# A change to a kernel

A Trainium2 kernel in raw Bass. Each change is traced through the code before it is run; then its result is given, and at the end why.

## The inputs

From the reference program:

~~~python
D_MODEL = 2048
BATCH = 1
SEQ = 256
DEPTH = 2
RET_HEADS = 4
RET_HEAD_DIM = D_MODEL // 8
RET_V_DIM = D_MODEL // 8
RET_W = RET_HEADS * RET_HEAD_DIM
RET_VW = RET_HEADS * RET_V_DIM
RET_CHUNK = 128
ROPE_BASE = 10000.0
LRU_W = D_MODEL // 2
LRU_BLOCKS = 8
LRU_BW = LRU_W // LRU_BLOCKS
LRU_CONV = 4
LRU_C = 8.0
MOBA_HEADS = 16
MOBA_HEAD_DIM = D_MODEL // MOBA_HEADS
MOBA_W = MOBA_HEADS * MOBA_HEAD_DIM
MOBA_BLOCK = 256
MOBA_TOPK = 3
MOBA_QCHUNK = 32
REL_BUCKETS = 32
REL_MAX_DIST = 128
D_FF = 11 * D_MODEL // 4
FFN_CONV = 3
EPS = 1e-6
EV_IN = 3 * RET_W + RET_VW + 2 * LRU_W
EV_CAT = RET_VW + LRU_W
OD_IN = 3 * MOBA_W
kernel_name = "hybrid_retention_rglru_moba_convffn"
_drawn_inputs = setup_inputs
def setup_inputs(seed: int = 0) -> dict:
    key = jax.random.key(seed)
    ks = jax.random.split(key, 24)
    ne = (DEPTH + 1) // 2
    no = DEPTH // 2
    f32 = jnp.float32
    def nrm(k, shape, fan):
        return jax.random.normal(k, shape, f32) * (fan ** -0.5)
    def gain(k, shape):
        return 1.0 + 0.02 * jax.random.normal(k, shape, f32)
    def small(k, shape):
        return 0.01 * jax.random.normal(k, shape, f32)
    u = jax.random.uniform(ks[11], (ne, LRU_W), f32, minval=0.9, maxval=0.999)
    p = u ** (1.0 / LRU_C)
    lam = jnp.log(p) - jnp.log1p(-p)
    return {
        "x": jax.random.normal(ks[0], (BATCH, SEQ, D_MODEL), f32),
        "norm_mix": gain(ks[1], (DEPTH, D_MODEL)),
        "norm_ffn": gain(ks[2], (DEPTH, D_MODEL)),
        "ev_w_in": nrm(ks[3], (ne, D_MODEL, EV_IN), D_MODEL),
        "ret_norm": gain(ks[4], (ne, RET_VW)),
        "lru_conv_w": nrm(ks[5], (ne, LRU_CONV, LRU_W), LRU_CONV),
        "lru_conv_b": small(ks[6], (ne, LRU_W)),
        "lru_w_a": nrm(ks[7], (ne, LRU_BLOCKS, LRU_BW, LRU_BW), LRU_BW),
        "lru_b_a": small(ks[8], (ne, LRU_W)),
        "lru_w_i": nrm(ks[9], (ne, LRU_BLOCKS, LRU_BW, LRU_BW), LRU_BW),
        "lru_b_i": small(ks[10], (ne, LRU_W)),
        "lru_lambda": lam,
        "ev_w_out": nrm(ks[12], (ne, EV_CAT, D_MODEL), EV_CAT),
        "od_w_in": nrm(ks[13], (no, D_MODEL, OD_IN), D_MODEL),
        "q_norm": gain(ks[14], (no, MOBA_HEAD_DIM)),
        "k_norm": gain(ks[15], (no, MOBA_HEAD_DIM)),
        "od_w_out": nrm(ks[16], (no, MOBA_W, D_MODEL), MOBA_W),
        "rel_bias": 0.1 * jax.random.normal(ks[17], (REL_BUCKETS, MOBA_HEADS), f32),
        "ffn_w_up": nrm(ks[18], (DEPTH, D_MODEL, 2 * D_FF), D_MODEL),
        "ffn_conv_w": nrm(ks[19], (DEPTH, FFN_CONV, 2 * D_FF), FFN_CONV),
        "ffn_conv_b": small(ks[20], (DEPTH, 2 * D_FF)),
        "ffn_w_down": nrm(ks[21], (DEPTH, D_FF, D_MODEL), D_FF),
    }
def setup_inputs(seed=0):
    import zlib
    import numpy as np
    out = dict(_drawn_inputs(seed))
    spreads = {}
    factors = {'norm_ffn': 2.71,
     'ret_norm': 6.013,
     'lru_conv_b': 2.689,
     'lru_b_a': 64.0,
     'lru_b_i': 54.247,
     'q_norm': 8.0,
     'k_norm': 8.0,
     'rel_bias': 26.333,
     'ffn_conv_b': 5.542}
    for name, (base, spread) in spreads.items():
        noise = np.random.default_rng([zlib.crc32(name.encode()), seed]).standard_normal(out[name].shape)
        drawn = base * np.exp(spread * noise) if base else spread * noise
        out[name] = __import__('jax').numpy.asarray(drawn.astype(out[name].dtype))
    for name, factor in factors.items():
        out[name] = (out[name] * factor).astype(out[name].dtype)
    return out
~~~

## The kernel

This version passes the check below. Parts that the changes do not touch are left out, as marked.

~~~python
import numpy as np
import concourse.bass as bass
from concourse import mybir
F32, F32R = mybir.dt.float32, mybir.dt.float32r
ALU, ACT, AX = mybir.AluOpType, mybir.ActivationFunctionType, mybir.AxisListType
P = 128
D = 2048
S = 256
KT = D // P
D_FF = 11 * D // 4
FT = D_FF // P
NB = 512
BT = NB // P
CT = 2
RING = 4
WARM = 14
LINE = 512
KC = KT // CT
FC = FT // CT
DOWN_HEAD, DOWN_TURNS, DOWN_TAIL = range(3 * RING), (3, FC // RING), range(FC // RING * RING, FC)
PAIRS = D_FF // NB
SQ = 32
QUADS = P // SQ
OUTB = D // NB
ROWS = OUTB - 1
MOVED_QK = 3
EPS = 1e-6
RET_HEADS, RET_DIM = 4, 256
LRU_TAPS, FFN_TAPS = 4, 3
HEADS, HEAD_DIM = 16, 128
REL_BUCKETS, REL_MAX_DIST = 32, 128
MASKED = -1e30
LOG1P_TERMS = 10
PARAM_FIELDS = [("gain", 4 * KT), ("ret_norm", 8), ("lru_conv_w", LRU_TAPS * 8), ("lru_conv_b", 8),
                ("lru_b_a", 8), ("lru_b_i", 8), ("lru_lambda", 8), ("q_norm", 1), ("k_norm", 1),
                ("ffn_conv_w", 2 * FFN_TAPS * 2 * FT), ("ffn_conv_b", 2 * 2 * FT)]
PARAM_AT = {}
N_PARAMS = 0
# ... lines 39 to 41 left out
EVEN_BLOCKS = [("xl", 0, 4096), ("xl", 1, 4608), ("gl", 0, 5120), ("gl", 1, 5632),
               ("q", 0, 0), ("k", 0, 1024), ("v", 0, 2048), ("g", 0, 3072),
               ("q", 1, 512), ("k", 1, 1536), ("v", 1, 2560), ("g", 1, 3584)]
ODD_BLOCKS = [(kind, i, at * D + i * NB) for i in range(4) for at, kind in enumerate("qkv")]
INB = len(EVEN_BLOCKS)
MOVED_IN = (2, 3, 4, 5, 7, 8)
EVEN_BANKS = [0, 4, 0, 2, 0, 2, 4, 0, 4, 0, 4, 0]
ODD_BANKS = [0, 6, 2] + [4, 6, 0] * 3
FREED_BY = [None, None, 0, 0, 2, 3, 1, 4, 6, 7, 8, 9]
OUT_BANKS = ((4, 0, 2, 4), (0, 4, 0, 4))
RET_SCORE_BANK, RET_OUT_BANK = (2, 6), (6, 4)
ATT_BANK = (0, 0, 0, 4)
LAYER_BLOCKS = INB + OUTB + 2 * PAIRS + OUTB
LAYER_TURNS = (INB * KC + OUTB * KC + 2 * PAIRS * KC + OUTB * FC) // RING
CROSSED_IN = sum(kind != "v" and b not in MOVED_IN for b, (kind, _, _) in enumerate(EVEN_BLOCKS))
class Phase:
    def __init__(self, layer):
        self.layer = layer
        self.n_in = layer * LAYER_BLOCKS
        self.n_out = self.n_in + INB
        self.n_up = self.n_out + OUTB
        self.n_down = self.n_up + 2 * PAIRS
        self.q_in = layer * LAYER_TURNS
        self.q_out = self.q_in + INB * KC // RING
        self.q_up = self.q_out + OUTB * KC // RING
        self.q_down = self.q_up + 2 * PAIRS * KC // RING
        self.m_in = layer * (len(MOVED_IN) + 2 * ROWS + 2 * PAIRS)
        self.m_out = self.m_in + (2 * MOVED_QK if layer else len(MOVED_IN))
        self.m_up = self.m_out + ROWS
        self.m_down = self.m_up + 2 * PAIRS
        self.cross_in = layer * (CROSSED_IN + 2)
        self.cross_out = self.cross_in + (0 if layer else CROSSED_IN)
        self.cross_up = self.cross_out + 1
        self.cross_down = self.cross_up
        self.normed_in = layer * (10 + 2 * PAIRS)
        self.normed_up = self.normed_in + (0 if layer else 10)
class Steps:
    def __init__(self, eng, sem):
        self.eng, self.sem, self.base, self.n = eng, sem, 0, 0
    def __call__(self, instruction):
        self.n += 1
        instruction.then_inc(self.sem, 1)
    def sync(self):
        self.eng.wait_ge(self.sem, self.base + self.n)
def spread(ap, n):
    return bass.AP(ap.tensor, ap.offset, [ap.ap[0], [0, n], ap.ap[1]])
def build(nc, x_t, params, w_gates, rope, decay, rel_bias, buckets, identity,
          w_in0, w_out0, w_up0, w_down0, w_in1, w_out1, w_up1, w_down1, out_t):
    w_in, w_out = (w_in0, w_in1), (w_out0, w_out1)
    w_up, w_down = (w_up0, w_up1), (w_down0, w_down1)
    phases = (Phase(0), Phase(1))
    at = [(nc.sbuf_base + LINE - 1) // LINE * LINE]
    def place(name, shape, dtype=F32, offset=None):
        size = int(np.prod(shape[1:])) * 4
        if offset is None:
            offset = at[0]
            at[0] += (size + 31) // 32 * 32
        return nc.alloc_sbuf_tensor_at(name, shape, dtype, offset=offset), offset
# ... lines 100 to 110 left out
    buf_v, _ = place("buf_v", [P, BT, S], F32, buf_v_at)
    ident, _ = place("ident", [P, P])
    ones, _ = place("ones", [P, P])
    ones_r, _ = place("ones_r", [P, P], F32R)
    sumsq, _ = place("sumsq", [P, S])
    rstd, _ = place("rstd", [P, S + 2])
# ... lines 117 to 122 left out
    stat_y, stat_v, stat_sum = hf[:, 0:S + 2], hf[:, 260:260 + S + 2], h[:, 3, :]
    ws = [act_at + 16 * 2 * S * 4]
    def work(name, shape, offset=None):
        if offset is None:
            offset = ws[0]
            ws[0] += int(np.prod(shape[1:])) * 4
            assert ws[0] <= act_at + FT * 2 * S * 4, name
        return place(name, shape, F32, offset)
# ... lines 131 to 158 left out
    bias_line = nc.dram_tensor("bias_line", (HEADS, 3 * P), F32, kind="Internal").ap()
    turn_line = nc.dram_tensor("turn_line", (P, QUADS, NB // QUADS * 2), F32, kind="Internal").ap()
    ps = nc.alloc_psum_tensor("ps", [P, 8, NB], F32)
    def sem(name):
        return nc.alloc_semaphore(name)
    landed = [sem(f"landed{s}") for s in range(RING)]
    hi_ready, lo_ready, chunk_used = sem("hi_ready"), sem("lo_ready"), sem("chunk_used")
    cross_copied, acc_drained, normed = sem("cross_copied"), sem("acc_drained"), sem("normed")
    first_loaded, gain_loaded = sem("first_loaded"), sem("gain_loaded")
    tile_landed, tile_hi, tile_lo, tail_done = sem("tile_landed"), sem("tile_hi"), sem("tile_lo"), sem("tail_done")
    x_loaded = [sem(f"x_loaded{j}") for j in range(4)]
    const_loaded, bias_tables_loaded, work_loaded = sem("const_loaded"), sem("bias_tables_loaded"), sem("work_loaded")
    consts_set, pads_set = sem("consts_set"), sem("pads_set")
    first_hi, first_lo, xs_hi, xs_lo = sem("first_hi"), sem("first_lo"), sem("xs_hi"), sem("xs_lo")
    squared, ss_added, ss_ready = sem("squared"), sem("ss_added"), sem("ss_ready")
    stat_summed, stat_read, stat_rsq, rstd_ready = sem("stat_summed"), sem("stat_read"), sem("stat_rsq"), sem("rstd_ready")
    dve_step, act_step = sem("dve_step"), sem("act_step")
    put_out, moved, added = sem("put_out"), sem("moved"), sem("added")
    tap_first, conv_done, gelu_done = sem("tap_first"), sem("conv_done"), sem("gelu_done")
    prod_ready, act_hi, act_lo = sem("prod_ready"), sem("act_hi"), sem("act_lo")
    lam_abs, lam_exp, lru_c_ready = sem("lam_abs"), sem("lam_exp"), sem("lru_c_ready")
    line_done, line_copied, line_stored = sem("line_done"), sem("line_copied"), sem("line_stored")
    bias_loaded = sem("bias_loaded")
    xc_first, xc_ready = sem("xc_first"), sem("xc_ready")
    gelu_gl = sem("gelu_gl")
    gates_done, gates_read, lru_tanh, lru_sqrt = sem("gates_done"), sem("gates_read"), sem("lru_tanh"), sem("lru_sqrt")
    mix_prod, mix_hi, mix_lo = sem("mix_prod"), sem("mix_hi"), sem("mix_lo")
    rot_ready, gate_silu = sem("rot_ready"), sem("gate_silu")
    ret_scored, ret_s_ready, ret_out = sem("ret_scored"), sem("ret_s_ready"), sem("ret_out")
    ret_squared, ret_copied, ret_summed, ret_rsq, ret_stat_read = (
        sem("ret_squared"), sem("ret_copied"), sem("ret_summed"), sem("ret_rsq"), sem("ret_stat_read"))
    ret_sq_hi, ret_split = sem("ret_sq_hi"), sem("ret_split")
    ones_rounded = sem("ones_rounded")
    qk_flipped = sem("qk_flipped")
# ... lines 193 to 200 left out
    X_ORDER = (3, 0, 1, 2)
# ... lines 202 to 209 left out
    h_tiles = h_quads.rearrange("p i (k n) -> p i k n", k=BT)
    def x_seq(ap):
        return ap.rearrange("p (i t r) -> p t i r", t=2, r=SQ)
    def xs_seq(ap):
        return ap.rearrange("p (t i r) -> p t i r", t=2, r=SQ)
    def by_quad(ap):
        return ap.rearrange("p (i n) -> p i n", i=QUADS)
    def param(name, k=0):
        c = PARAM_AT[name] + k
        return par[:, c:c + 1]
    def tiles(bank, n=4):
        return ps[:, bank:bank + (n + 1) // 2, :].rearrange("p b (u s) -> p (b u) s", s=S)[:, 0:n, :]
    qk_raw = [buf[:, :, :].rearrange("p (t u) s -> p t (u s)", t=2) for buf in (buf_g, buf_v)]
    qk_sum, qk_mean, qk_root, qk_tmp = (qk_small[:, k, :] for k in range(4))
    def chunk_end(q, c):
        return RING * q + c + 1
    MIX_ORDER = ([4, 5, 6, 7, 0, 1, 2, 3], list(range(KC)))
# ... lines 227 to 229 left out
    def _(sp):
        def load(w, q, c, cols, rows):
            s = c % RING
            turn = q + c // RING
            if not (isinstance(turn, int) and turn == 0):
                sp.wait_ge(lo_ready, RING * (turn - 1) + s + 1)
            src = w[bass.ds(rows * (CT * P), CT * P), cols].rearrange("(t p) n -> p t n", p=P)
            sp.dma_start(raw[:, s, :, :], src).then_inc(landed[s], 16)
        def put(n):
            sp.wait_ge(acc_drained, n + 1)
            write_quads()
        def put_x(k):
            sp.wait_ge(x_flipped, k + 1)
            write_quads()
        def put_qk(k):
            sp.wait_ge(qk_flipped, k + 1)
            write_quads()
        def write_quads():
            for i in range(QUADS):
                dst = turn_line[:, i, :].rearrange("(g c) n -> c g n", g=QUADS)
                sp.dma_start(dst, flip_quads[i * SQ:(i + 1) * SQ, :, :]).then_inc(put_out, 16)
        def fetch(k):
            sp.wait_ge(put_out, 16 * QUADS * (k + 1))
            sp.dma_start(h_quads[:, :, :], turn_line[:, :, :]).then_inc(moved, 16)
        for ph in phases:
            l = ph.layer
# ... lines 256 to 332 left out
    def _(pool):
        nc.gpsimd.memset(ones[:, :], 1.0).then_inc(consts_set, 1)
        pool.wait_ge(consts_set, 1)
        nc.gpsimd.memset(rel_ext[REL_BUCKETS:REL_BUCKETS + 1, :], MASKED).then_inc(consts_set, 1)
        pool.dma_start(rel_ext[0:REL_BUCKETS, :], rel_bias).then_inc(bias_tables_loaded, 16)
        pool.dma_start(bucket_t[0:REL_BUCKETS + 1, :], buckets).then_inc(bias_tables_loaded, 16)
        pool.wait_ge(chunk_used, KC - 1)
        pool.dma_start(gates_w[:, :, :, :], w_gates).then_inc(work_loaded, 16)
        pool.dma_start(rope_t[:, :, :], rope).then_inc(work_loaded, 16)
# ... lines 342 to 345 left out
        pool.wait_ge(line_stored, 16)
        pool.wait_ge(chunk_used, RING * LAYER_TURNS)
        hankel = bass.AP(bias_line.tensor, 0, [[1, P], [3 * P, HEADS], [1, S]])
        pool.dma_start(bias[:, :, :], hankel).then_inc(bias_loaded, 16)
# ... lines 350 to 354 left out
    def _(eng):
        act_f = nc.scalar.activation
        step = Steps(eng, act_step)
# ... lines 358 to 360 left out
        eng.wait_ge(consts_set, 1)
        act_f(ones_r[:, :], ones[:, :], ACT.Copy).then_inc(ones_rounded, 1)
        def split(q, c):
            s, turn = c % RING, q + c // RING
            eng.wait_ge(landed[s], 16 * (turn + 1))
            if not (isinstance(turn, int) and turn == 0):
                eng.wait_ge(chunk_used, RING * (turn - 1) + s + 1)
            act_f(w_hi[:, s, :, :], raw[:, s, :, :], ACT.Copy).then_inc(hi_ready, 1)
        def copy_cross(n, used, group):
            eng.wait_ge(chunk_used, used)
            if not (isinstance(n, int) and n == 0):
                eng.wait_ge(acc_drained, n)
            act_f(cross[:, :, :], ps[:, 4 * group:4 * group + 4, S:2 * S], ACT.Copy).then_inc(cross_copied, 1)
        def split_x(j, norm):
            for t in range(j * BT, (j + 1) * BT):
                to, x = xs[:, t, 0, :], x_res[:, t, :]
                if norm % 2:
                    to, x = xs_seq(to), x_seq(x)
                ins = act_f(to, x, ACT.Copy, scale=param("gain", norm * KT + t))
            ins.then_inc(xs_hi, 1)
            square_x(j, norm)
        def square_x(j, norm):
            eng.wait_ge(ss_added, 3 * norm + max(j - 1, 0))
            dst = buf_g if j else buf_v
            act_f(dst[:, :, :], x_res[:, j * BT:(j + 1) * BT, :], ACT.Square).then_inc(squared, 1)
        def split_x_pair(c):
            for t in range(CT * c, CT * (c + 1)):
                ins = act_f(xs[:, t, 0, :], x_res[:, t, :], ACT.Copy, scale=param("gain", t))
            ins.then_inc(first_hi, 1)
        def residual(stage, j, n, used, group, norm):
            if stage == 2:
                copy_cross(n, used, group)
            if stage == 3:
                eng.wait_ge(acc_drained, n + 1)
                split_x(j, norm)
        def residual_rows(stage, j, norm, added_to):
            if stage == 8:
                eng.wait_ge(added, added_to + j + 1)
                split_x(j, norm)
        def x_copy(k):
            eng.wait_ge(moved, 16 * (phases[1].m_down + k + 1))
            for t in range(2):
                to = x_nat[:, X_ORDER[k], t, :].rearrange("p (k g c) -> p k g c", k=BT, g=QUADS)
                act_f(to, h_by_tile[:, t], ACT.Copy).then_inc(x_natural, 1)
        def stats(norm):
            eng.wait_ge(stat_read, norm + 1)
            act_f(stat_y, stat_v, ACT.Abs_reciprocal_sqrt).then_inc(stat_rsq, 1)
        def mlp_post(stage, ph, half, j):
            k = ph.layer * 2 * PAIRS + 2 * j + half
            pad = pad_v if half else pad_g
            if stage == 8:
                eng.wait_ge(normed, ph.normed_up + 2 * j + half + 1)
                for t in range(BT):
                    w = conv_at(ph.layer, FFN_TAPS - 1, half, j, t)
                    b = conv_b_at(ph.layer, half, j, t)
                    ins = act_f(by_quad(pad[:, t, 0:S]), h_tiles[:, :, t, :], ACT.Identity, scale=w, bias=b)
                ins.then_inc(tap_first, 1)
            if stage == 11 and half == 0:
                eng.wait_ge(conv_done, k + 1)
                act_f(pad_g[:, :, 0:S], pad_g[:, :, 0:S], ACT.Gelu_apprx_tanh).then_inc(gelu_done, 1)
            if stage == 12 and half == 1:
                g = ph.layer * PAIRS + j
                eng.wait_ge(prod_ready, g + 1)
                act_f(act[:, bass.ds(j * BT, BT), 0, :], pad_v[:, :, 0:S], ACT.Copy).then_inc(act_hi, 1)
        def conv_at(layer, tap, half, j, t):
            base = PARAM_AT["ffn_conv_w"] + (layer * FFN_TAPS + tap) * 2 * FT + half * FT + t
            return par[:, bass.ds(base + j * BT, 1)]
        def conv_b_at(layer, half, j, t):
            base = PARAM_AT["ffn_conv_b"] + layer * 2 * FT + half * FT + t
            return par[:, bass.ds(base + j * BT, 1)]
        def lru_conv_first(half):
            eng.wait_ge(normed, half + 1)
            for t in range(BT):
                k = half * BT + t
                ins = act_f(xc[:, k, :], h[:, t, :], ACT.Identity, scale=param("lru_conv_w", (LRU_TAPS - 1) * 8 + k),
                            bias=param("lru_conv_b", k))
            ins.then_inc(xc_first, 1)
# ... lines 438 to 453 left out
        def lru_root(half):
            eng.wait_ge(lru_tanh, half + 1)
            act_f(buf_g[:, :, :], lru_t[:, :, :], ACT.Sqrt, scale=-1.0).then_inc(lru_sqrt, 1)
        def mix_split(k, first_tile, src):
            eng.wait_ge(mix_prod, k + 1)
            if k == 0:
                eng.wait_ge(line_stored, 16)
            act_f(act[:, first_tile:first_tile + BT, 0, :], src, ACT.Copy).then_inc(mix_hi, 1)
        def gelu_branch(half):
            eng.wait_ge(normed, 3 + half)
            for t in range(2):
                to = gl_gelu[:, half * BT:(half + 1) * BT, t * P:(t + 1) * P].rearrange("p k (i r) -> p k i r", r=SQ)
                ins = act_f(to, h_rows[:, t], ACT.Gelu_apprx_tanh)
            ins.then_inc(gelu_gl, 1)
        def silu_gate(grp):
            eng.wait_ge(normed, (7, 10)[grp])
            if grp:
                act_f(ret_gate[:, :, :], h[:, :, :], ACT.Silu).then_inc(gate_silu, 1)
            else:
                for t in range(2):
                    to = ret_gate[:, :, t * P:(t + 1) * P].rearrange("p k (i r) -> p k i r", r=SQ)
                    ins = act_f(to, h_rows[:, t], ACT.Silu)
                ins.then_inc(gate_silu, 1)
        def ret_square(grp):
            eng.wait_ge(ret_out, grp + 1)
            act_f(ret_sq[:, :, :], tiles(RET_OUT_BANK[grp]), ACT.Square).then_inc(ret_squared, 1)
            eng.wait_ge(ret_squared, grp + 1)
            act_f(sq_hi[:, :, :], ret_sq[:, :, :], ACT.Copy).then_inc(ret_sq_hi, 1)
        def ret_rsqrt(grp):
            eng.wait_ge(ret_stat_read, grp + 1)
            act_f(buf_g[:, 0:2, :], buf_g[:, 2:4, :], ACT.Abs_reciprocal_sqrt).then_inc(ret_rsq, 1)
        def qk_square(i, is_k):
            eng.wait_ge(acc_drained, phases[1].n_in + 3 * i + is_k + 1)
            for t in range(2):
                for a in range(BT):
                    k = BT * t + a
                    ins = act_f(att_sq[:, a, t * P:(t + 1) * P], qk_raw[is_k][:, t, a * P:(a + 1) * P], ACT.Square,
                                accum_out=qk_sum[:, k:k + 1])
            ins.then_inc(qk_squared, 1)
        def qk_rsqrt(i, is_k):
            eng.wait_ge(qk_stat_read, 2 * i + is_k + 1)
            act_f(qk_root, qk_mean, ACT.Abs_reciprocal_sqrt).then_inc(qk_rsq, 1)
        def qk_copy_moved(i, is_k):
            eng.wait_ge(moved, 16 * (phases[1].m_in + 2 * i + is_k + 1))
            for t in range(2):
                to = (ak if is_k else aq)[:, i % 2, :, t * P:(t + 1) * P].rearrange("p k (i r) -> p k i r", r=SQ)
                ins = act_f(to, h_rows[:, t], ACT.Copy, scale=param("k_norm" if is_k else "q_norm"))
            ins.then_inc(qk_ready, 1)
        def qk_copy(i, is_k):
            eng.wait_ge(qk_turned, 2 * (i - MOVED_QK) + is_k + 1)
            act_f((ak if is_k else aq)[:, i % 2, :, :], tiles(ODD_BANKS[3 * i + is_k]), ACT.Copy,
                  scale=param("k_norm" if is_k else "q_norm")).then_inc(qk_ready, 1)
        def exps(i, heads):
            eng.wait_ge(negmax_ready, i + 1)
            for b in heads:
                for r, part in enumerate((slice(0, P), slice(P, 3 * P))):
                    k = 2 * b + r
                    ins = act_f(probs[:, b, part], probs[:, b, part], ACT.Exp, bias=small[:, 1, k:k + 1],
                                accum_out=small[:, 2, k:k + 1])
            ins.then_inc(exp_done, 1)
        def copy_turned(i):
            eng.wait_ge(turned, i + 1)
            act_f(probs_t[:, :, :], ps[:, ATT_BANK[i]:ATT_BANK[i] + BT, 0:3 * P], ACT.Copy).then_inc(turned_copied, 1)
        def att_split(i):
            eng.wait_ge(pv_done, i + 1)
            act_f(act[:, i * BT:(i + 1) * BT, 0, :], tiles(ATT_BANK[i]), ACT.Copy).then_inc(mix_hi, 1)
        def even_post(b, stage):
            ph = phases[0]
# ... lines 522 to 566 left out
        for ph in phases:
            l = ph.layer
            post = odd_post if l else even_post
            for b in range(INB):
                if (l, b) == (0, 1):
                    eng.wait_ge(const_loaded, 16)
                for c in range(KC):
                    if (l, b, c) == (0, 0, 0):
# ... lines 575 to 577 left out
                        eng.wait_ge(tile_landed, 16)
                        act_f(w_hi[:, 0, 0, :], raw[:, 0, 0, :], ACT.Copy).then_inc(tile_hi, 1)
                        eng.wait_ge(landed[0], 16)
                        act_f(w_hi[:, 0, 1, :], raw[:, 0, 1, :], ACT.Copy).then_inc(hi_ready, 1)
                        continue
                    if (l, b) == (0, 0):
# ... lines 584 to 591 left out
                    if (l, b, c) == (0, 0, 5):
                        eng.wait_ge(line_done, 1)
                        act_f(line[0:HEADS, :], ps[0:HEADS, 5, 0:3 * P], ACT.Copy).then_inc(line_copied, 1)
                    if (l, b, c) == (0, 1, 4):
                        eng.wait_ge(lam_abs, 1)
                        act_f(small[:, 1, :], small[:, 0, :], ACT.Exp, scale=-1.0).then_inc(lam_exp, 1)
                    post(b, c)
                    if (b, c) == (1, 0):
# ... lines 600 to 646 left out
    def _(pe):
        mm = nc.tensor.matmul
        def chunk_products(q, c, src, kt, group, first, last, tile_wait=None):
# ... lines 650 to 654 left out
            for u in range(CT):
# ... lines 656 to 658 left out
                def hi(m):
                    return mm(ps[:, 4 * group + m, :], w_hi[:, s, u, m * P:(m + 1) * P], rhs,
                              start=first and u == 0, stop=False)
                def lo(m):
                    return mm(ps[:, 4 * group + m, 0:S], w_lo[:, s, u, m * P:(m + 1) * P], rhs[:, 0:S],
                              start=False, stop=last and u == CT - 1)
                for m in range(0, BT, 2):
# ... lines 666 to 668 left out
                    ins = lo(m + 1)
            ins.then_inc(chunk_used, 1)
        def chunk_rows(q, c, kt, bank, first, last, tail):
            s, turn = c % RING, q + c // RING
# ... lines 673 to 681 left out
            if not tail:
                ins.then_inc(chunk_used, 1)
        def chunk_values(q, c, bank, first, last):
            s, turn = c % RING, q + c // RING
            pe.wait_ge(lo_ready, RING * turn + s + 1)
            for u in range(CT):
                for t in range(2):
                    x_hi, x_lo = (xs[:, CT * (c % KC) + u, a, t * P:(t + 1) * P] for a in range(2))
                    out = ps[:, bank + t, :]
                    mm(out, x_hi, w_hi[:, s, u, :], start=first and u == 0, stop=False)
                    mm(out, x_hi, w_lo[:, s, u, :], start=False, stop=False)
                    ins = mm(out, x_lo, w_hi[:, s, u, :], start=False, stop=last and u == CT - 1)
            ins.then_inc(chunk_used, 1)
        def stats(norm):
            pe.wait_ge(ss_ready, norm + 1)
            mm(ps[:, 4, 0:S], ones[:, :], sumsq[:, :], start=True, stop=True)
            for t in range(2):
                ins = mm(ps[:, 4, S + t:S + t + 1], sumsq[:, t * P:(t + 1) * P], ones[:, 0:1], start=True, stop=True)
            ins.then_inc(stat_summed, 1)
        def lru_gate_products(half):
            pe.wait_ge(xc_ready, half + 1)
            if half == 0:
                pe.wait_ge(work_loaded, 16 * 4)
            pe.wait_ge(acc_drained, 2)
            if half:
                pe.wait_ge(gates_read, 1)
            for g in range(2):
                for t in range(BT):
                    ins = mm(tiles(4 + 2 * g)[:, t, :], gates_w[:, g, half * BT + t, :], xc[:, half * BT + t, :],
                             start=True, stop=True)
            ins.then_inc(gates_done, 1)
        def ret_scores(grp):
            pe.wait_ge(rot_ready, 2 * grp + 2)
            pe.wait_ge(acc_drained, (6, 10)[grp])
            if grp:
                pe.wait_ge(ret_copied, 1)
            for a in range(2):
                for keys, queries, to in ((slice(0, P), slice(0, S), slice(0, S)),
                                          (slice(P, S), slice(P, S), slice(S, S + P))):
                    for e in range(2):
                        ins = mm(ps[:, RET_SCORE_BANK[grp] + a, to], rk[:, 2 * a + e, keys], rq[:, 2 * a + e, queries],
                                 start=e == 0, stop=e == 1)
            ins.then_inc(ret_scored, 1)
        def weighted_values(out, values, cols, weights):
            mm(out, values[:, 0, cols], weights[:, 0:S], start=True, stop=False, skip_group_check=True)
            return mm(out[:, P:S], values[:, 1, cols], weights[:, S:S + P], start=False, stop=True, skip_group_check=True)
        def ret_values(grp):
            pe.wait_ge(ret_s_ready, grp + 1)
            pe.wait_ge(acc_drained, (6, 10)[grp] + 1)
            for a in range(2):
                for e in range(2):
                    cols = slice((2 * a + e) * P, (2 * a + e + 1) * P)
                    ins = weighted_values(tiles(RET_OUT_BANK[grp])[:, 2 * a + e, :], rv, cols, ret_s[:, a, :])
            ins.then_inc(ret_out, 1)
        def ret_sums(grp):
            pe.wait_ge(ret_split, grp + 1)
            if grp == 0:
                pe.wait_ge(ones_rounded, 1)
            for a in range(2):
                for k, (e, part) in enumerate(((0, sq_hi), (0, sq_lo), (1, sq_hi), (1, sq_lo))):
                    ins = mm(ps[:, RET_SCORE_BANK[grp], a * S:(a + 1) * S], ones_r[:, :], part[:, 2 * a + e, :],
                             start=k == 0, stop=k == 3)
            ins.then_inc(ret_summed, 1)
# ... lines 745 to 757 left out
        def qk_turn(i, is_k):
            pe.wait_ge(qk_scaled, 2 * i + is_k + 1)
            to = tiles(ODD_BANKS[3 * i + is_k])
            for a in range(BT):
                for t in range(2):
                    ins = nc.tensor.transpose(to[:, a, t * P:(t + 1) * P], qk_raw[is_k][:, t, a * P:(a + 1) * P], ident[:, :])
            ins.then_inc(qk_turned, 1)
        def scores(i):
            pe.wait_ge(qk_ready, 2 * i + 2)
            if i < 3:
                pe.wait_ge(acc_drained, phases[1].n_in + 3 * i + 3)
            for b in range(BT):
                q, k = aq[:, i % 2, b, :], ak[:, i % 2, b, :]
                mm(ps[:, ATT_BANK[i] + b, 0:P], q[:, 0:P], k[:, 0:P], start=True, stop=True)
                ins = mm(ps[:, ATT_BANK[i] + b, P:3 * P], q[:, P:S], k[:, 0:S], start=True, stop=True)
            ins.then_inc(scored, 1)
        def turn(i):
            pe.wait_ge(probs_ready, i + 1)
            for b in range(BT):
                for r in range(3):
                    part = slice(r * P, (r + 1) * P)
                    ins = nc.tensor.transpose(ps[:, ATT_BANK[i] + b, part], probs[:, b, part], ident[:, :])
            ins.then_inc(turned, 1)
        def att_values(i):
            pe.wait_ge(turned_copied, i + 1)
            pe.wait_ge(acc_drained, phases[1].n_in + 3 * i + 3)
            for b in range(BT):
                cols = slice(b * P, (b + 1) * P)
                ins = weighted_values(tiles(ATT_BANK[i])[:, b, :], av[:, i % 2], cols, probs_t[:, b, :])
            ins.then_inc(pv_done, 1)
        def odd_extra(b, c):
            i, kind = b // 3, b % 3
            if kind in (1, 2) and c == 6 and i >= MOVED_QK:
                qk_turn(i, kind - 1)
            if (b, c) in ((3, 5), (6, 5), (9, 5), (12, 0)):
                scores(i - 1)
            if (b, c) in ((4, 3), (7, 3), (10, 3), (12, 4)):
                turn((4, 7, 10, 12).index(b))
            if (b, c) in ((4, 6), (7, 6), (10, 6), (12, 5)):
                att_values((4, 7, 10, 12).index(b))
            if (b, c) in ((5, 0), (8, 0), (11, 0)):
                pe.wait_ge(mix_lo, 4 + i)
        def bias_line_product():
            pe.wait_ge(consts_set, 2)
            pe.wait_ge(bias_tables_loaded, 16 * 2)
            mm(ps[0:HEADS, 5, 0:3 * P], rel_ext[0:REL_BUCKETS + 1, :], bucket_t[0:REL_BUCKETS + 1, :],
               start=True, stop=True).then_inc(line_done, 1)
        pe.wait_ge(consts_set, 1)
        for _ in range(WARM):
            mm(ps[:, 7, 0:P], ones[:, :], ones[:, :], start=True, stop=True)
        for ph in phases:
# ... lines 809 to 867 left out
            def down_chunk(b, t, i):
                straight = isinstance(t, int)
                chunk_products(ph.q_down + t, FC * b + i, act, CT * RING * t + CT * i, b % 2,
                               straight and i == 0, straight and i == FC - 1)
            for b in range(OUTB):
# ... lines 873 to 876 left out
                if l or b < ROWS:
                    for c in range(FC):
                        if b == 0 and c % 2 == 0:
                            pe.wait_ge(act_lo, PAIRS * l + c // 2 + 1)
                        chunk_rows(ph.q_down, FC * b + c, CT * c, 2 * b if l else 4 * (b % 2), c == 0, c == FC - 1,
                                   (l, b, c) == (1, OUTB - 1, FC - 1))
# ... lines 883 to 891 left out
    def _(eng):
        v = nc.vector
        stt, tt, ts = v.scalar_tensor_tensor, v.tensor_tensor, v.tensor_scalar
        step = Steps(eng, dve_step)
        def split(q, c):
            s, turn = c % RING, q + c // RING
            eng.wait_ge(hi_ready, RING * turn + s + 1)
            tt(w_lo[:, s, :, :], raw[:, s, :, :], w_hi[:, s, :, :].bitcast(F32), ALU.subtract).then_inc(lo_ready, 1)
        def drain_normed(n, n_cross, n_normed, group):
            eng.wait_ge(cross_copied, n_cross)
            step.sync()
            tt(h[:, :, :], ps[:, 4 * group:4 * group + 4, 0:S], cross[:, :, :], ALU.add).then_inc(acc_drained, 1)
            eng.wait_ge(acc_drained, n + 1)
            tt(h[:, :, :], h[:, :, :], spread(rstd[:, 0:S], BT), ALU.mult).then_inc(normed, 1)
            eng.wait_ge(normed, n_normed)
        def flip_block(n, bank):
            eng.wait_ge(chunk_used, RING * 2 * (n + 1))
            step.sync()
            step(v.transpose(flip_by_seq[:, 0], flip_from[:, bank]))
            v.transpose(flip_by_seq[:, 1], flip_from[:, bank + 1]).then_inc(acc_drained, 1)
            eng.wait_ge(acc_drained, n + 1)
        def norm_moved(move, n_normed):
            eng.wait_ge(moved, 16 * (move + 1))
            step.sync()
            for t in range(2):
                r = rstd[:, t * P:(t + 1) * P].rearrange("p (i r) -> p i r", r=SQ)
                scale = bass.AP(r.tensor, r.offset, [r.ap[0], [0, BT], r.ap[1], r.ap[2]])
                ins = tt(h_rows[:, t], h_rows[:, t], scale, ALU.mult)
                if t == 0:
                    step(ins)
            ins.then_inc(normed, 1)
            eng.wait_ge(normed, n_normed)
        def drain_values(n, used, bank, dst):
            eng.wait_ge(chunk_used, used)
            step.sync()
            step(ts(dst[:, 0, :], ps[:, bank, :], rstd[:, S:S + 1], None, ALU.mult))
            ts(dst[:, 1, :], ps[:, bank + 1, :], rstd[:, S + 1:S + 2], None, ALU.mult).then_inc(acc_drained, 1)
            eng.wait_ge(acc_drained, n + 1)
        def add_residual(j, n, n_cross, group):
            eng.wait_ge(cross_copied, n_cross)
            x = x_res[:, j * BT:(j + 1) * BT, :]
            step.sync()
            step(tt(x, x, cross[:, :, :], ALU.add))
            step.sync()
            tt(x, x, ps[:, 4 * group:4 * group + 4, 0:S], ALU.add).then_inc(acc_drained, 1)
            eng.wait_ge(acc_drained, n + 1)
        def split_x(j, norm):
            eng.wait_ge(xs_hi, 4 * (norm - 1) + j + 1)
            for t in range(j * BT, (j + 1) * BT):
                operands = [(xs[:, t, 1, :], x_res[:, t, :], xs[:, t, 0, :].bitcast(F32))]
                if norm % 2:
                    to, x, x_hi = operands[0]
                    operands = [(xs_seq(to)[:, k], x_seq(x)[:, k], xs_seq(x_hi)[:, k]) for k in range(2)]
                for to, x, x_hi in operands:
                    ins = stt(out=to, in0=x, scalar=param("gain", norm * KT + t), in1=x_hi, op0=ALU.mult, op1=ALU.subtract)
            ins.then_inc(xs_lo, 1)
        def split_x_pair(c):
            eng.wait_ge(first_hi, c + 1)
            for t in range(CT * c, CT * (c + 1)):
                ins = stt(out=xs[:, t, 1, :], in0=x_res[:, t, :], scalar=param("gain", t),
                          in1=xs[:, t, 0, :].bitcast(F32), op0=ALU.mult, op1=ALU.subtract)
            ins.then_inc(first_lo, 1)
        def sum_squares(j, norm):
            if j == 0:
                return
            eng.wait_ge(squared, 4 * norm + j + 1)
            step.sync()
            if j < 3:
                tt(buf_v[:, :, :], buf_v[:, :, :], buf_g[:, :, :], ALU.add).then_inc(ss_added, 1)
                eng.wait_ge(ss_added, 3 * norm + j)
            if j == 2:
                if norm:
                    eng.wait_ge(rstd_ready, norm)
                step(tt(buf_v[:, 0:2, :], buf_v[:, 0:2, :], buf_v[:, 2:4, :], ALU.add))
                step.sync()
                step(tt(sumsq[:, :], buf_v[:, 0, :], buf_v[:, 1, :], ALU.add))
            if j == 3:
                step(tt(buf_g[:, 0:2, :], buf_g[:, 0:2, :], buf_g[:, 2:4, :], ALU.add))
                step.sync()
                tt(stat_sum, buf_g[:, 0, :], buf_g[:, 1, :], ALU.add).then_inc(ss_added, 1)
                eng.wait_ge(ss_added, 3 * norm + 3)
                tt(sumsq[:, :], sumsq[:, :], stat_sum, ALU.add).then_inc(ss_ready, 1)
                eng.wait_ge(ss_ready, norm + 1)
        def residual(stage, j, n, n_cross, group, norm):
            if stage == 2:
                add_residual(j, n, n_cross, group)
            if stage == 4 and norm is not None:
                split_x(j, norm)
            if stage == 5 and norm is not None:
                sum_squares(j, norm)
        def residual_rows(stage, j, norm, n, used, added_to, move):
            if stage == 2:
                eng.wait_ge(chunk_used, used)
                step.sync()
                bank = OUT_BANKS[norm // 2][j] if norm % 2 else 4 * (j % 2)
                step(v.transpose(flip_by_seq[:, 0], flip_from[:, bank]))
                v.transpose(flip_by_seq[:, 1], flip_from[:, bank + 1]).then_inc(acc_drained, 1)
                eng.wait_ge(acc_drained, n + 1)
            if stage == 7:
                eng.wait_ge(moved, 16 * (move + 1))
                step.sync()
                for t in range(2):
# ... lines 994 to 1003 left out
        def flip_x(k):
            j = X_ORDER[k]
            step.sync()
            for t in range(2):
                x = x_res[:, j * BT:(j + 1) * BT, t * P:(t + 1) * P].rearrange("p k (i r) -> p i k r", r=SQ)
                ins = v.transpose(flip_by_tile[:, t], x)
                if t == 0:
                    step(ins)
            ins.then_inc(x_flipped, 1)
        def newton(y, x, t):
            step.sync()
            step(stt(out=t, in0=y, scalar=-0.5, in1=y, op0=ALU.mult, op1=ALU.mult))
            step.sync()
            step(tt(t, t, x, ALU.mult))
            step.sync()
        def stats(norm):
            eng.wait_ge(stat_summed, norm + 1)
            step.sync()
            ts(stat_v, ps[:, 4, 0:S + 2], 1.0 / D, EPS, ALU.mult, ALU.add).then_inc(stat_read, 1)
            eng.wait_ge(stat_read, norm + 1)
        def stats_newton(norm):
            eng.wait_ge(stat_rsq, norm + 1)
            newton(stat_y, stat_v, rstd[:, :])
            stt(out=rstd[:, :], in0=rstd[:, :], scalar=1.5, in1=stat_y, op0=ALU.add, op1=ALU.mult).then_inc(rstd_ready, 1)
            eng.wait_ge(rstd_ready, norm + 1)
        def mlp_post(stage, ph, half, j):
            n, k = ph.n_up + 2 * j + half, ph.layer * 2 * PAIRS + 2 * j + half
            pad = pad_v if half else pad_g
            if stage == 2:
                eng.wait_ge(chunk_used, chunk_end(ph.q_up + 4 * j + 2 * half, KC - 1))
                step(v.transpose(flip_by_seq[:, 0], flip_from[:, 4 * half]))
                v.transpose(flip_by_seq[:, 1], flip_from[:, 4 * half + 1]).then_inc(acc_drained, 1)
                eng.wait_ge(acc_drained, n + 1)
            if stage == 7:
                eng.wait_ge(moved, 16 * (ph.m_up + 2 * j + half + 1))
                r = by_quad(rstd[:, 0:S])
                scale = bass.AP(r.tensor, r.offset, [r.ap[0], r.ap[1], [0, BT], r.ap[2]])
                tt(h_tiles, h_tiles, scale, ALU.mult).then_inc(normed, 1)
                eng.wait_ge(normed, ph.normed_up + 2 * j + half + 1)
            if stage == 9:
                eng.wait_ge(tap_first, k + 1)
                for t in range(BT):
                    to = by_quad(pad[:, t, 1:S + 1])
                    step(stt(out=to, in0=h_tiles[:, :, t, :], scalar=conv_at(ph.layer, 1, half, j, t),
                             in1=to, op0=ALU.mult, op1=ALU.add))
            if stage == 10:
                step.sync()
                for t in range(BT):
                    to = by_quad(pad[:, t, 2:S + 2])
                    ins = stt(out=to, in0=h_tiles[:, :, t, :], scalar=conv_at(ph.layer, 0, half, j, t),
                              in1=to, op0=ALU.mult, op1=ALU.add)
                    if t < BT - 1:
                        step(ins)
                ins.then_inc(conv_done, 1)
                eng.wait_ge(conv_done, k + 1)
            if half and stage >= 11:
                g = ph.layer * PAIRS + j
                if stage == 11:
                    eng.wait_ge(gelu_done, g + 1)
                    tt(pad_v[:, :, 0:S], pad_v[:, :, 0:S], pad_g[:, :, 0:S], ALU.mult).then_inc(prod_ready, 1)
                    eng.wait_ge(prod_ready, g + 1)
                if stage == 13:
                    eng.wait_ge(act_hi, g + 1)
                    tiles_j = bass.ds(j * BT, BT)
                    tt(act[:, tiles_j, 1, :], pad_v[:, :, 0:S], act[:, tiles_j, 0, :].bitcast(F32),
                       ALU.subtract).then_inc(act_lo, 1)
                    eng.wait_ge(act_lo, g + 1)
        def conv_at(layer, tap, half, j, t):
            base = PARAM_AT["ffn_conv_w"] + (layer * FFN_TAPS + tap) * 2 * FT + half * FT + t
            return par[:, bass.ds(base + j * BT, 1)]
# ... lines 1074 to 1132 left out
        def lru_scan(stage, half):
# ... lines 1134 to 1146 left out
            if stage == 6:
                eng.wait_ge(gelu_gl, half + 1)
                step.sync()
                tt(buf_v[:, :, :], buf_v[:, :, :], gl_gelu[:, half * BT:(half + 1) * BT, :], ALU.mult).then_inc(mix_prod, 1)
            if stage == 7:
                mix_split(half, 8 + half * BT, buf_v[:, :, :])
        def mix_split(k, first_tile, src):
            eng.wait_ge(mix_hi, k + 1)
            part = act[:, first_tile:first_tile + BT, :, :]
            tt(part[:, :, 1, :], src, part[:, :, 0, :].bitcast(F32), ALU.subtract).then_inc(mix_lo, 1)
            eng.wait_ge(mix_lo, k + 1)
        def rotate(part, k, dst):
# ... lines 1159 to 1171 left out
            if part == 1:
                a, b, d = (m[:, :, :].rearrange("p (h u) s -> p h u s", u=2) for m in (rot_a, rot_b, dst))
                step.sync()
                step(tt(d[:, :, 0, :], a[:, :, 0, :], b[:, :, 1, :], ALU.subtract))
                tt(d[:, :, 1, :], b[:, :, 0, :], a[:, :, 1, :], ALU.add).then_inc(rot_ready, 1)
                eng.wait_ge(rot_ready, k + 1)
        def ret_decay(grp):
            eng.wait_ge(ret_scored, grp + 1)
            step.sync()
            for a in range(2):
                d = decay_t[:, 2 * grp + a, :]
                step(tt(ret_s[:, a, 0:S], ps[:, RET_SCORE_BANK[grp] + a, 0:S], d, ALU.mult))
                ins = tt(ret_s[:, a, S:S + P], ps[:, RET_SCORE_BANK[grp] + a, S:S + P], d[:, 0:P], ALU.mult)
                if a == 0:
                    step(ins)
            ins.then_inc(ret_s_ready, 1)
        def ret_copy(grp):
            eng.wait_ge(ret_squared, grp + 1)
            step.sync()
            v.tensor_copy(ret_o[:, :, :], tiles(RET_OUT_BANK[grp])).then_inc(ret_copied, 1)
        def ret_square_lo(grp):
            eng.wait_ge(ret_sq_hi, grp + 1)
            step.sync()
            tt(sq_lo[:, :, :], ret_sq[:, :, :], sq_hi[:, :, :].bitcast(F32), ALU.subtract).then_inc(ret_split, 1)
            eng.wait_ge(ret_split, grp + 1)
        def ret_norm(stage, grp):
            y, x, t = buf_g[:, 0:2, :], buf_g[:, 2:4, :], buf_v[:, 0:2, :]
            if stage == 0:
                eng.wait_ge(ret_summed, grp + 1)
                eng.wait_ge(ret_copied, grp + 1)
                step.sync()
                ts(x, tiles(RET_SCORE_BANK[grp], 2), 1.0 / RET_DIM, EPS, ALU.mult, ALU.add).then_inc(ret_stat_read, 1)
                eng.wait_ge(ret_stat_read, grp + 1)
            elif stage == 1:
# ... lines 1206 to 1260 left out
        def h_free(b):
            if b in (3, 4):
                eng.wait_ge(xc_first, 2)
            if b in (4, 5):
                eng.wait_ge(gelu_gl, b - 3)
            if b == 2:
                eng.wait_ge(xc_first, 1)
            if b >= 9:
                eng.wait_ge(gate_silu, 1)
        def qk_stats(i, is_k):
            k = 2 * i + is_k
            eng.wait_ge(qk_squared, k + 1)
            step.sync()
            ts(qk_mean, qk_sum, 1.0 / HEAD_DIM if is_k else 1.0, EPS if is_k else EPS * HEAD_DIM,
               ALU.mult, ALU.add).then_inc(qk_stat_read, 1)
            eng.wait_ge(qk_stat_read, k + 1)
        def qk_scale(i, is_k):
# ... lines 1278 to 1290 left out
        def qk_flip(i, is_k):
            if 2 * i + is_k:
                eng.wait_ge(qk_ready, 2 * i + is_k)
            for t in range(2):
                x = qk_raw[is_k][:, t, :].rearrange("p (k g c) -> p g k c", g=QUADS, c=SQ)
                ins = v.transpose(flip_by_seq[:, t], x)
                if t == 0:
                    step(ins)
            ins.then_inc(qk_flipped, 1)
# ... lines 1300 to 1313 left out
        def normalise(i):
            eng.wait_ge(exp_done, 2 * i + 2)
            step(v.reciprocal(small[:, 3, :], small[:, 2, :]))
            step.sync()
            for b in range(BT):
                for r, part in enumerate((slice(0, P), slice(P, 3 * P))):
                    k = 2 * b + r
                    ins = ts(probs[:, b, part], probs[:, b, part], small[:, 3, k:k + 1], None, ALU.mult)
                    if k < 2 * BT - 1:
                        step(ins)
            ins.then_inc(probs_ready, 1)
            eng.wait_ge(probs_ready, i + 1)
# ... lines 1326 to 1348 left out
        for ph in phases:
# ... lines 1350 to 1415 left out
            for b in range(OUTB):
                for c in range(FC) if b == 0 else DOWN_HEAD:
# ... lines 1418 to 1427 left out
                    elif c == 11:
                        eng.wait_ge(chunk_used, RING * ph.q_down + FC * b)
                        eng.wait_ge(x_natural, 2 * (b + 1))
                        x = x_nat[:, b - 1, :, :]
                        tt(x, x, ps[:, 2 * (b - 1):2 * b, :], ALU.add).then_inc(acc_drained, 1)
                if b == 0:
                    continue
# ... lines 1435 to 1439 left out
        for t in range(2):
            x = x_nat[:, OUTB - 1, t, :]
            eng.wait_ge(tail_done, t + 1)
            tt(x, x, ps[:, 2 * (OUTB - 1) + t, :], ALU.add).then_inc(last_added, 1)
    block.__exit__(None, None, None)
def tables():
    half = RET_DIM // 2
# ... lines 1447 to 1459 left out
    return rope, decay.transpose(1, 0, 2).astype(np.float32), buckets, np.eye(P, dtype=np.float32)
def kernel(**inputs):
# ... lines 1462 to 1464 left out
    def by_tile(v):
        return v.reshape(-1, P).T
# ... lines 1467 to 1481 left out
    aps = [nc.dram_tensor(k, v.shape, mybir.dt.from_np(v.dtype), kind="ExternalInput").ap() for k, v in arrays.items()]
    out = nc.dram_tensor("out_t", (P, S // P, D), F32, kind="ExternalOutput").ap()
# ... lines 1484 to 1488 left out
~~~

## The check

Each version is built for the chip and then run in the instruction-level simulator with its race detector on. The run must end, and the outputs must be finite and agree with the reference within bounds. A version can fail by a data race, a semaphore race, a deadlock, NaN or inf, wrong values, a read of memory that it has not written, or a refusal by the build. The simulator fills memory that was never written with NaN and refuses most reads of bytes that still belong to an earlier tile. The race detector takes semaphore waits and drains, with what follows from them, as order. Queue order serves between TensorE's matmuls and transposes, except in the row-tile case below; on another engine it does not order a compute instruction's write after an earlier compute instruction's read, whatever the distance. It also counts as data races, when nothing orders them, two engines on one PSUM bank and 32-partition quadrant, reads included; two matmuls from different row tiles of one tiling mode into one bank and quadrant; and two Pool instructions in which different Q7 cores both read or both write the same 16 partitions, the cores being counted from each operand's start partition. A wait on an engine's compute instruction covers its earlier compute instructions. Most reads of SBUF or PSUM bytes last written under another tensor's name are refused, padding included.

## Change 1, to the kernel above

~~~diff
--- before.py
+++ after.py
@@ -73,8 +73,7 @@
         self.cross_out = self.cross_in + (0 if layer else CROSSED_IN)
         self.cross_up = self.cross_out + 1
         self.cross_down = self.cross_up
-        self.normed_in = layer * (10 + 2 * PAIRS)
-        self.normed_up = self.normed_in + (0 if layer else 10)
+        self.scaled_up = layer * 2 * PAIRS
 class Steps:
     def __init__(self, eng, sem):
         self.eng, self.sem, self.base, self.n = eng, sem, 0, 0
@@ -174,6 +173,7 @@
     stat_summed, stat_read, stat_rsq, rstd_ready = sem("stat_summed"), sem("stat_read"), sem("stat_rsq"), sem("rstd_ready")
     dve_step, act_step = sem("dve_step"), sem("act_step")
     put_out, moved, added = sem("put_out"), sem("moved"), sem("added")
+    rows_scaled = sem("rows_scaled")
     tap_first, conv_done, gelu_done = sem("tap_first"), sem("conv_done"), sem("gelu_done")
     prod_ready, act_hi, act_lo = sem("prod_ready"), sem("act_hi"), sem("act_lo")
     lam_abs, lam_exp, lru_c_ready = sem("lam_abs"), sem("lam_exp"), sem("lru_c_ready")
@@ -408,8 +408,15 @@
         def mlp_post(stage, ph, half, j):
             k = ph.layer * 2 * PAIRS + 2 * j + half
             pad = pad_v if half else pad_g
+            if stage == 2:
+                eng.wait_ge(chunk_used, chunk_end(ph.q_up + 4 * j + 2 * half, KC - 1))
+                eng.wait_ge(rstd_ready, 2 * ph.layer + 2)
+                for t in range(2):
+                    row = ps[:, 4 * half + t, :]
+                    ins = act_f(row, row, ACT.Copy, scale=rstd[:, S + t:S + t + 1])
+                ins.then_inc(rows_scaled, 1)
             if stage == 8:
-                eng.wait_ge(normed, ph.normed_up + 2 * j + half + 1)
+                eng.wait_ge(moved, 16 * (ph.m_up + 2 * j + half + 1))
                 for t in range(BT):
                     w = conv_at(ph.layer, FFN_TAPS - 1, half, j, t)
                     b = conv_b_at(ph.layer, half, j, t)
@@ -696,7 +703,8 @@
             pe.wait_ge(ss_ready, norm + 1)
             mm(ps[:, 4, 0:S], ones[:, :], sumsq[:, :], start=True, stop=True)
             for t in range(2):
-                ins = mm(ps[:, 4, S + t:S + t + 1], sumsq[:, t * P:(t + 1) * P], ones[:, 0:1], start=True, stop=True)
+                tokens = x_seq(sumsq[:, :])[:, t] if norm % 2 else sumsq[:, t * P:(t + 1) * P]
+                ins = mm(ps[:, 4, S + t:S + t + 1], tokens, ones[:, 0:1], start=True, stop=True)
             ins.then_inc(stat_summed, 1)
         def lru_gate_products(half):
             pe.wait_ge(xc_ready, half + 1)
@@ -1030,16 +1038,10 @@
             n, k = ph.n_up + 2 * j + half, ph.layer * 2 * PAIRS + 2 * j + half
             pad = pad_v if half else pad_g
             if stage == 2:
-                eng.wait_ge(chunk_used, chunk_end(ph.q_up + 4 * j + 2 * half, KC - 1))
+                eng.wait_ge(rows_scaled, ph.scaled_up + 2 * j + half + 1)
                 step(v.transpose(flip_by_seq[:, 0], flip_from[:, 4 * half]))
                 v.transpose(flip_by_seq[:, 1], flip_from[:, 4 * half + 1]).then_inc(acc_drained, 1)
                 eng.wait_ge(acc_drained, n + 1)
-            if stage == 7:
-                eng.wait_ge(moved, 16 * (ph.m_up + 2 * j + half + 1))
-                r = by_quad(rstd[:, 0:S])
-                scale = bass.AP(r.tensor, r.offset, [r.ap[0], r.ap[1], [0, BT], r.ap[2]])
-                tt(h_tiles, h_tiles, scale, ALU.mult).then_inc(normed, 1)
-                eng.wait_ge(normed, ph.normed_up + 2 * j + half + 1)
             if stage == 9:
                 eng.wait_ge(tap_first, k + 1)
                 for t in range(BT):
~~~

### Trace

1. The hunks, in order.
 - `Phase`: `normed_in` and `normed_up` go; `scaled_up = layer * 2 * PAIRS` comes in.
 - New semaphore `rows_scaled`.
 - ScalarE `mlp_post`: a new stage 2 scales PSUM banks `4 * half + t` in place by `rstd[:, S + t]` and increments `rows_scaled`. Stage 8 waits on `moved` instead of `normed`.
 - TensorE `stats`: for odd norms the stationary operand becomes `x_seq(sumsq[:, :])[:, t]`.
 - VectorE `mlp_post`: stage 2 waits on `rows_scaled` instead of `chunk_used`. Stage 7 is removed: a wait on `moved`, an in-place multiply of `h_tiles`, an increment of `normed` and a wait on it.

2. Do the rows and the scale name the same tokens? For an odd norm, `split_x` writes `xs` through `xs_seq`, reading `x_seq(x)`. Residual column i·64 + t·32 + r therefore goes to xs column t·128 + i·32 + r. Row tile t, partition i·32 + r, holds token i·64 + t·32 + r. For t=1, partition 37 (i=1, r=5) that is token 101. The new `x_seq(sumsq)[:, t]` lists columns i·64 + t·32 + r in the order i, r, so its column 37 is also token 101. The product with `ones[:, 0:1]` puts that sum on partition 37 of column S+1. `newton(stat_y, stat_v, rstd[:, :])` and the following `stt` cover all S+2 columns. Even norms keep the old slice, which `drain_values` uses. The removed multiply used `by_quad(rstd[:, 0:S])` in natural token order, so one factor per token moves from after the transpose to before it. The values agree.

3. Are the operands legal? The stationary operand is [128, 4, 32], with steps 64 and 1 inside a partition: dim 0 steps one row, 128 columns, fp32. The Trainium skill's SBUF page says later dims are element steps along the partition, which this keeps. The output is [128, 1] in bank 4. How the builder checks a three-dimensional stationary operand is not printed; the element count is right. The ScalarE access is 128 × 512 fp32 in one bank, read and written in place. The Trainium skill's PSUM page allows ScalarE both, with 4-byte writes. A [128, 1] scale with `ACT.Copy` is the form `split_x` has.

4. Which `rstd_ready` count is needed? The FFN norm of layer l is norm 2l+1 and `stats_newton` increments once per norm, so its value is written at count 2l+2: 2 and 4. The line waits for `2 * ph.layer + 2`. Could `rstd` be rewritten under ScalarE's read? The next write is a later `stats_newton` on VectorE, which by then has waited `rows_scaled` for every block of the layer. WAR is ordered.

5. Can that new wait deadlock? ScalarE would hang if its own `stats(2l+1)` stood after stage 2 of the first up block. The call sites are among lines left out. Printed constraints place the norm early: it uses bank 4, which half 1 (block 1 of the up phase) overwrites from its first chunk. `stat_sum` is `h[:, 3, :]`, and if `hf` is the flat view of `h`, `stat_y` and `stat_v` lie where the first fetch lands, after VectorE's stage 2. That points to `stats_newton` before that stage. No printed line contradicts this.

6. Is ScalarE's stage 2 reached? Its earlier stages were 8, 11 and 12; KC is 16/2 = 8, so a block's post spans two blocks of chunks. Whether the ScalarE loop calls `mlp_post` with stages below 8 is in left-out lines. If it did not, VectorE would wait for ever on `rows_scaled`. The printed code cannot settle it.

7. Counts on `rows_scaled`. First: layer 0, j=0, half 0 waits 1. Middle: j=5, half 1 waits 12. Last of layer 0: PAIRS = 5632/512 = 11, j=10, half 1 waits 22. Layer 1 starts at scaled_up 22 and waits 23. ScalarE alone increments, once per block, on the second row's instruction, whose completion covers the first. The waits match.

8. PSUM ordering on banks 4·half and 4·half+1. TensorE finishes block b; ScalarE waits `chunk_used` for its last chunk. VectorE transposes only after `rows_scaled`, then increments `acc_drained`. TensorE's reuse two blocks later depends on `acc_drained`, which covers ScalarE through VectorE's wait. Meanwhile TensorE fills the other half's banks. ScalarE does not touch the bits; each new accumulation opens with a start. No collision.

9. What went with stage 7: the wait on `moved` before VectorE reads `h_tiles`. ScalarE stage 8 now waits `16 * (ph.m_up + 2 * j + half + 1)`, reads h, and increments `tap_first`; VectorE stage 9 waits `tap_first`. So VectorE's reads follow the fetch transitively.

10. Does the flip buffer lose its guard? VectorE's next stage 2 overwrites what the previous put reads. For block k the stage 9 runs at chunk 1 of the second following block, one chunk before stage 2 of block k+1. Independently, `rows_scaled` for k+1 comes from ScalarE after its stage 8 wait on `moved` of k; that fetch followed `put_out` in full. Both paths close it, and `turn_line` reuse and the `moved` counts as well.

11. Do the pads lose theirs? `normed` at stage 7 covered earlier VectorE reads of pads. For `pad_g`, half 0 of j is block 2j; ScalarE writes it at block 2j+2, chunk 0. Its last reader, the product of j−1, runs at block 2j+1, chunk 3. The `acc_drained` behind the fetch only covers VectorE up to chunk 2 of that block. But ScalarE's stage 12 of half 1, j−1, at chunk 4, waits `prod_ready`, which covers the read. For `pad_v`, ScalarE writes at block 2j+3, and VectorE's stage 13 of j−1 is at block 2j+1, chunk 5. The `acc_drained` behind the fetch is issued at block 2j+2, chunk 2, later on VectorE. Ordered.

12. WAR on `h` itself: the next fetch follows `acc_drained` of k+1. ScalarE's read is before it through `tap_first`. VectorE's stage 10 read of block k falls in the same chunk 2 as stage 2 of k+1; the left-out call order decides that, and the diff leaves it alone.

13. Counts on `normed`: printed users in layer 0 are literals up to 10, before any up block. The odd layer added none under the old `normed_in + 0`. The up blocks no longer increment it and no printed line reads `normed_in`; left-out calls may pass it, unseen.

14. Weighing: every printed suspicion closes. The riskiest access is ScalarE's overwrite of `pad_g`, closed by `eng.wait_ge(prod_ready, g + 1)` in stage 12. The remaining doubt is the unseen ScalarE call sites, where a hang would be the failure. The forecast is that the version passes.

Verdict before the run: it passes the check (chance of passing: 79 in 100).

### Result

The version was refused by the build.

~~~text
AssertionError: matmul: the stationary operand (lhsT) lowers to [[256, 128], [64, 4], [1, 32]], which must be a [K, M] pattern with exactly one free dimension (got 3 dims including the partition dim); slice or rearrange lhsT so its free dims merge (the compiler back end: "RHS AP can only have one free dimension")
  line 1486, in kernel: build(nc, *aps, out)
  line 653, in build: @block.tensor
  line 867, in _: stats(2 * l + 1)
  line 707, in stats: ins = mm(ps[:, 4, S + t:S + t + 1], tokens, ones[:, 0:1], start=True, stop=True)
~~~

## Trying a fix

The build refuses the stationary operand of `mm(ps[:, 4, S + t:S + t + 1], tokens, ones[:, 0:1], ...)` in `stats(2 * l + 1)`. Change 1's `tokens` line makes it `x_seq(sumsq[:, :])[:, t]`, which lowers to `[256, 128], [64, 4], [1, 32]`: four runs of 32 columns, 64 apart, so `[64, 4]` and `[1, 32]` cannot merge. Step 3 checked partition step and element count, but left the builder's rule open. A repair can supply the same tokens as 128 adjacent columns. VectorE can write odd norms' sums through `xs_seq`, reading through `x_seq`; the old slice is then in row order. Both addends, `sumsq` and `stat_sum`, need it, so their in-place addition stays aligned. `rstd[:, 0:S]` follows that order, but its odd-norm reader was the removed stage 7; likely no left-out line reads it.

~~~diff
--- before.py
+++ after.py
@@ -704,6 +704,5 @@
             mm(ps[:, 4, 0:S], ones[:, :], sumsq[:, :], start=True, stop=True)
             for t in range(2):
-                tokens = x_seq(sumsq[:, :])[:, t] if norm % 2 else sumsq[:, t * P:(t + 1) * P]
-                ins = mm(ps[:, 4, S + t:S + t + 1], tokens, ones[:, 0:1], start=True, stop=True)
+                ins = mm(ps[:, 4, S + t:S + t + 1], sumsq[:, t * P:(t + 1) * P], ones[:, 0:1], start=True, stop=True)
             ins.then_inc(stat_summed, 1)
         def lru_gate_products(half):
@@ -960,4 +959,8 @@
                           in1=xs[:, t, 0, :].bitcast(F32), op0=ALU.mult, op1=ALU.subtract)
             ins.then_inc(first_lo, 1)
+        def row_sum(to, a, b, norm):
+            if norm % 2:
+                to, a, b = xs_seq(to), x_seq(a), x_seq(b)
+            return tt(to, a, b, ALU.add)
         def sum_squares(j, norm):
             if j == 0:
@@ -973,9 +976,9 @@
                 step(tt(buf_v[:, 0:2, :], buf_v[:, 0:2, :], buf_v[:, 2:4, :], ALU.add))
                 step.sync()
-                step(tt(sumsq[:, :], buf_v[:, 0, :], buf_v[:, 1, :], ALU.add))
+                step(row_sum(sumsq[:, :], buf_v[:, 0, :], buf_v[:, 1, :], norm))
             if j == 3:
                 step(tt(buf_g[:, 0:2, :], buf_g[:, 0:2, :], buf_g[:, 2:4, :], ALU.add))
                 step.sync()
-                tt(stat_sum, buf_g[:, 0, :], buf_g[:, 1, :], ALU.add).then_inc(ss_added, 1)
+                row_sum(stat_sum, buf_g[:, 0, :], buf_g[:, 1, :], norm).then_inc(ss_added, 1)
                 eng.wait_ge(ss_added, 3 * norm + 3)
                 tt(sumsq[:, :], sumsq[:, :], stat_sum, ALU.add).then_inc(ss_ready, 1)
~~~

The stationary operand is again 128 adjacent columns, and column t·128 + i·32 + r of `sumsq` holds token i·64 + t·32 + r, as the rows do. No instruction, wait or count is added. The three free dimensions are new for these additions, though `norm_moved` appears to use as many. An unseen odd-norm reader of `rstd[:, 0:S]`, or a ScalarE call site that never reaches stage 2, remains the main risk. A pass is more likely. Chance of passing: 77 in 100.

The patched version passed the check.

The run confirms that the operand fault is gone and that no other one shows; the patched version was not run on a chip. The patch cures the fault, and the scaling by rows stays. It gives up natural token order in odd norms' `rstd[:, 0:S]`; that nothing left out needs it was a guess, which the run bears out. A separate [P, S] tile in row order for the stationary operand would also meet the build's rule and keep that order, if SBUF has room for it; it was not tried. No hunk was tested alone.

## Why change 1 failed

The rule is in the build's message: a stationary operand has exactly one free dimension. Two axes merge into one where the outer step equals the inner step times the inner count; here the outer step is 64 and the inner axis is 32 columns of step 1. Before the change a plain slice, one contiguous run of 128 columns, kept these lines legal for odd and even norms alike.

On a chip. The build refuses this version, so no program exists and nothing reaches a chip.

The trace in hindsight. Step 3 went wrong. It had the shape, "[128, 4, 32], with steps 64 and 1 inside a partition", and wrote "How the builder checks a three-dimensional stationary operand is not printed; the element count is right." It went on as if a legal partition dimension were enough, and step 14 named only the unseen ScalarE call sites as a remaining doubt.

The printed code held a hint: every printed stationary operand of the earlier kernel is a single run along one free axis, such as `w_hi[:, s, u, m * P:(m + 1) * P]` or `ones[:, :]`. The rearranged `qk_raw[is_k][:, t, a * P:(a + 1) * P]` is cut to one run before it reaches TensorE. The limit itself stands in no printed line of the kernel; the message supplies it. Step 2's token arithmetic was right: the patched version relies on the same mapping.

To carry over. When a change passes a rearranged view to a matmul as its stationary operand, write out its step and count pairs and check that the free dimensions merge into one; a legal partition dimension and the right element count are not enough.
